# A change to a kernel

A Trainium2 kernel in raw Bass. Each change is traced through the code before it is run; then its result is given, and at the end why.

## The inputs

From the reference program:

~~~python
D_MODEL = 1024
BATCH = 1
SEQ = 1024
DEPTH = 1
DEC_BATCH = 1
DEC_SEQ = 32
PAST_LEN = 1024
CHUNK = 64
N_HEADS = 16
N_KV_HEADS = 4
HEAD_DIM = 64
GROUP = N_HEADS // N_KV_HEADS
WINDOW = 128
N_BACK_CHUNKS = WINDOW // CHUNK
D_ATTN = N_HEADS * HEAD_DIM
D_KV = N_KV_HEADS * HEAD_DIM
D_LRU = D_MODEL
N_LRU_BLOCKS = 16
LRU_BLOCK = D_LRU // N_LRU_BLOCKS
LRU_C = 8.0
LRU_CONV_W = 4
D_FF = 3 * D_MODEL
FFN_CONV_W = 3
N_BRANCH = 2
D_IN = 2 * D_LRU + D_ATTN + 2 * D_KV + N_BRANCH * D_MODEL
IN_SPLITS = [D_LRU, 2 * D_LRU, 2 * D_LRU + D_ATTN, 2 * D_LRU + D_ATTN + D_KV, 2 * D_LRU + D_ATTN + 2 * D_KV]
EPS = 1e-6
NEG = -1e30
kernel_name = "hawk_swa_sink_convffn_stream"
~~~

The reference program's inputs, by name, type and shape:

~~~text
x_prompt: float32 [1, 1024, 1024]
x_sample: float32 [1, 32, 1024]
state_lru_conv: float32 [1, 1, 3, 1024]
state_lru_h: float32 [1, 1, 1024]
cache_k: float32 [1, 1, 128, 4, 64]
cache_v: float32 [1, 1, 128, 4, 64]
state_ffn_conv: float32 [1, 1, 2, 3072]
g_mix: float32 [1, 1024]
w_in: float32 [1, 1024, 5632]
b_gate: float32 [1, 2048]
w_lru_conv: float32 [1, 4, 1024]
b_lru_conv: float32 [1, 1024]
w_lru_a: float32 [1, 16, 64, 64]
b_lru_a: float32 [1, 1024]
w_lru_i: float32 [1, 16, 64, 64]
b_lru_i: float32 [1, 1024]
lru_lambda: float32 [1, 1024]
g_q: float32 [1, 64]
g_k: float32 [1, 64]
attn_sink: float32 [1, 16]
w_br_lru: float32 [1, 1024, 1024]
w_br_attn: float32 [1, 1024, 1024]
w_out: float32 [1, 1024, 1024]
g_ffn: float32 [1, 1024]
w_up: float32 [1, 1024, 6144]
w_ffn_conv: float32 [1, 3, 3072]
b_ffn_conv: float32 [1, 3072]
w_down: float32 [1, 3072, 1024]
~~~

## The kernel

This version passes the check below. Parts that the changes do not touch are left out, as marked.

~~~python
from contextlib import ExitStack
import concourse.bass as bass
import numpy as np
from concourse import mybir
F32 = mybir.dt.float32
F32R = mybir.dt.float32r
ACT = mybir.ActivationFunctionType
ALU = mybir.AluOpType
AXX = mybir.AxisListType.X
P = 128
DM, SEQ, DSEQ, PAD = 1024, 1024, 32, 4
NH, NKV, HD, CHUNK, WIN = 16, 4, 64, 64, 128
DFF = 3 * DM
KT = DM // P
FT = DFF // P
SMP = SEQ + PAD
T = SMP + DSEQ
CHUNKS = [(0, 354), (354, 354), (708, 352)]
NC = SEQ // CHUNK
EPS = 1e-6
LRU_HIST, FFN_HIST = 3, 2
ATT_PAIRS = 3
PAIR_G1 = 2 * ATT_PAIRS
PAIR_R = PAIR_G1 + KT
PAIR_G0 = PAIR_R + KT
# ... lines 26 to 28 left out
PAIRS_PER_PART = KT + KT // 2
# ... lines 30 to 35 left out
Y_ACT = dict(G1=6 * ATT_PAIRS)
# ... lines 37 to 40 left out
START = 4
# ... lines 42 to 70 left out
def build(nc, xT, W, wab, vecs, mats, kc, vc, yT, o_lconv, o_h, o_fconv, o_kp, o_ks, o_vp, o_vs):
    ctx = ExitStack()
    with ctx:
# ... lines 74 to 86 left out
        FULL = [P, KT, T]
        x_hi, _ = place("x_hi", FULL, F32R)
        x_lo, _ = place("x_lo", FULL, F32R)
# ... lines 90 to 96 left out
        q2 = sb("q2", [P, NC + 1, 4 * CHUNK], F32, at_c + 4 * T * 4)
        qT = sb("qT", [P, 4, T], F32, at_e)
        kN = sb("kN", [P, T], F32, at_e + 4 * T * 4)
        row_bytes = (4 * T + 31) // 32 * 32
        kG = sb("kG", [P, T], F32, at_e + 4 * T * 4 + row_bytes)
        vT = sb("vT", [P, T], F32, at_e + 4 * T * 4 + 2 * row_bytes)
# ... lines 103 to 112 left out
        ident, ones, bones = mat[:, 0, :], mat[:, 1, :], mat[:, 2, :]
# ... lines 114 to 159 left out
        bank = [bankpair[b // 2][:, b % 2, :] for b in range(8)]
# ... lines 161 to 167 left out
        def row(t, k, c0, cn):
            if isinstance(k, int):
                return t[:, k, c0:c0 + cn]
            return t[:, bass.ds(k, 1), c0:c0 + cn].rearrange("p a n -> p (a n)")
# ... lines 172 to 177 left out
        s_wab = sem("lru_gate_weights_loaded")
        wx_loaded, wy_loaded = sem("wx_loaded"), sem("wy_loaded")
        wx_ready, wy_ready = sem("wx_ready"), sem("wy_ready")
        w_hi_done = sem("w_hi_done")
        x_done, y_done = sem("x_done"), sem("y_done")
        x_act, y_act = sem("x_freed_by_act"), sem("y_freed_by_act")
# ... lines 184 to 189 left out
        k_ps, k_rt, k_rdy = (sem(f"knorm_{x}") for x in ("psum", "root", "ready"))
        q_sq, q_ps, q_rt = sem("q_squares"), sem("q_sums"), sem("q_root")
        a_stg, a_S, a_stat, a_exp, a_nrm, a_T, a_ev, a_evv, a_O, a_hi, a_lo = (
            sem(f"att_{x}") for x in ("staged", "scores", "stats", "exp", "normalised", "transposed", "p_copied",
                                      "v_copied", "out", "hi", "lo"))
        r_u, r_fix, r_x0, r_xc, r_ps, r_tanh, r_sqa, r_om, r_root, r_h, r_gelu, r_z, r_hi, r_lo = (
# ... lines 196 to 200 left out
        s_out = sem("outputs_stored")
        s_own = [sem(f"own_{x}") for x in ("pool", "pe", "act")]
        block = ctx.enter_context(nc.Block())
        NB = NC + 1
        STG = 3 * NC + 5
        GEN = NC - 4
        @block.sync
        def _(sp):
# ... lines 209 to 213 left out
            sp.dma_start(w_raw[0][:, :], W[0]).then_inc(wx_loaded, 16)
            sp.dma_start(w_raw[1][:, :], W[1]).then_inc(wy_loaded, 16)
# ... lines 216 to 218 left out
            with sp.Fori(0, NPAIR - 1) as i:
                for s, (done, loaded) in enumerate(((x_done, wx_loaded), (y_done, wy_loaded))):
                    sp.wait_ge(done, i * 3 + 3)
                    sp.dma_start(w_raw[s][:, :], W[bass.ds(i * 2 + (2 + s), 1)].rearrange("a p n -> (a p) n")).then_inc(loaded, 16)
            sp.wait_ge(r_lo, START + 3 * KT)
            sp.dma_start(o_lconv, st_lconv[:, :, :, :]).then_inc(s_out, 16)
            sp.dma_start(o_h, st_h[:, :, :]).then_inc(s_out, 16)
            sp.wait_ge(f_lo, 3 * FT)
            sp.dma_start(o_fconv, st_fconv[:, :, :, :]).then_inc(s_out, 16)
            for k in range(KT):
                sp.wait_ge(x_dve if k % 2 == 0 else y_dve, (X_END if k % 2 == 0 else Y_END) - 3 * (KT // 2 - 1 - k // 2))
                sp.dma_start(yT[k], resid[:, k, :]).then_inc(s_out, 16)
# ... lines 231 to 238 stand in the diff
                    nc.gpsimd.tensor_scalar(w_hi[s][:, :], w_raw[s][:, :], 1.0, 0.0, ALU.mult, ALU.add).then_inc(w_hi_done, 1)
                    pool.wait_ge(w_hi_done, p * 2 + (s + 1))
                    nc.gpsimd.tensor_tensor(w_lo[s][:, :], w_raw[s][:, :], w_hi[s][:, :].bitcast(F32), ALU.subtract).then_inc(ready, 1)
            def norm(which):
                for n, (c0, cn) in enumerate(CHUNKS):
                    with pool.Fori(0, 2) as i:
                        for h in range(3):
                            pool.wait_ge(n_hi, i * 4 + (KT * (3 * which + n) + h + 1))
# ... lines 247 to 259 stand in the diff
                B0, p0 = NB * a, ATT_PAIRS * a
# ... lines 261 to 278 stand in the diff
                                      qT[:, :, SMP:T]).then_inc(a_stg, 1)
                nc.gpsimd.tensor_scalar(ks[0][:, 0:WIN], kcs[:, a, :], V("g_q"), 0.0, ALU.mult, ALU.add).then_inc(a_stg, 1)
# ... lines 281 to 286 stand in the diff
            with pool.Fori(0, NPAIR - PAIR_F - 1) as i:
                split(i + (PAIR_F + 1))
        @block.tensor
        def _(pe):
            def chunk(s, n, hi, lo, before=None):
                cc, cn = CHUNKS[n]
                for k in range(KT):
                    if before is not None:
                        before(k)
# ... lines 296 to 298 left out
                last.then_inc(x_done if s == 0 else y_done, 1)
            def tile(s, i, p0, hi, lo, free=None, freed=None, before=None, after=None):
                pe.wait_ge(wx_ready if s == 0 else wy_ready, i + (p0 + 1))
                for n, (c0, cn) in enumerate(CHUNKS):
                    if free is not None:
                        pe.wait_ge(free, freed + (n - 2))
                    chunk(s, n, hi, lo, None if before is None else lambda k: before(n, k))
                    if after is not None:
                        after(n)
            def loop_tiles(p0, trips, hix, lox, hiy, loy, fx, x0, fy, y0):
                with pe.Fori(0, trips) as i:
                    tile(0, i, p0, hix, lox, fx, i * 3 + x0)
                    tile(1, i, p0, hiy, loy, fy, i * 3 + y0)
            def last_row(sem_, value):
                def before(n, k):
                    if k == KT - 1:
                        pe.wait_ge(sem_, value + (n + 1))
                return before
            def normed(which):
                def before(n, k):
                    if k % 4 == 0:
                        groups = 2 * (3 * which + n) + k // 4 + 1
                        pe.wait_ge(n_lo, START + groups)
                        pe.wait_ge(n_lop, START + 3 * groups)
                return before
# ... lines 324 to 330 left out
                    if b % 3 == 0:
                        pe.wait_ge(n_dg, 3 * which + n + 1)
                    last = nc.tensor.matmul(bank[5 + n][:, off:off + P], ones, dg[:, b, :], start=True, stop=True)
                    if b % 3 == 2:
                        last.then_inc(n_bc, 1)
            pe.wait_ge(s_vec, 32)
# ... lines 337 to 363 stand in the diff
                        for u in range(units):
                            v = units * e + u
                            last = nc.tensor.matmul(bank[2 * s + v // 2][:, (v % 2) * 192:(v % 2) * 192 + keys],
                                                    qs[s][64 * e:64 * e + 64, 2 * u:2 * u + 2, :], ks[s][64 * e:64 * e + 64, 0:keys],
                                                    start=True, stop=True)
                    last.then_inc(a_S, 1)
                def groups_of(keys):
                    return [(0, min(keys, P))] + ([(P, keys - P)] if keys > P else [])
                def transposes(b, s, keys, units, staged):
                    groups = groups_of(keys)
                    pe.wait_ge(a_stg, staged)
                    pe.wait_ge(a_evv, b)
                    pe.wait_ge(a_ev, b)
                    for g, (k0, kn) in enumerate(groups):
                        nc.tensor.transpose(bank[6][0:kn, g * P:g * P + P], vs[s][:, k0:k0 + kn], ident)
                    pe.wait_ge(a_nrm, b + 1)
                    for g, (k0, kn) in enumerate(groups):
                        for v in range(2 * units):
                            last = nc.tensor.transpose(bank[4 + g][0:kn, v * P:v * P + P], pr[s][:, v, k0:k0 + kn], ident)
                    last.then_inc(a_T, 1)
                def product(b, keys, units):
                    groups = groups_of(keys)
                    pe.wait_ge(a_ev, b + 1)
                    pe.wait_ge(a_evv, b + 1)
                    pe.wait_ge(a_lo, b)
                    rows = units * P
                    for e in range(2):
                        for g, (k0, kn) in enumerate(groups):
                            last = nc.tensor.matmul(bank[7][64 * e:64 * e + 64, 0:rows], vt[g][0:kn, 64 * e:64 * e + 64],
                                                    pt[g][0:kn, e * rows:e * rows + rows], start=(g == 0), stop=(g == len(groups) - 1))
# ... lines 394 to 407 stand in the diff
                for e in range(2):
                    last = nc.tensor.matmul(bank[e][:, 0:WIN + DSEQ], qs[0][64 * e:64 * e + 64, 0:2, :],
                                            ks[0][64 * e:64 * e + 64, 0:WIN + DSEQ], start=True, stop=True)
# ... lines 411 to 424 stand in the diff
                tile(0, 0, p0 + 1, c_hi, d_lo, before=before)
                tile(1, 0, p0 + 1, x_hi, x_lo, y_act, ya + 3)
                with pe.Fori(0, KT - 3) as i:
                    tile(0, i, p0 + 2, c_hi, d_lo, x_dve, i * 3 + (xd + 3))
                    tile(1, i, p0 + 2, x_hi, x_lo, y_act, i * 3 + (ya + 6))
                tile(0, 0, p0 + KT - 1, c_hi, d_lo, x_dve, xd + 3 * (KT - 2))
                tile(1, 0, p0 + KT - 1, c_hi, d_lo, y_act, ya + 3 * (KT - 1))
            gated(PAIR_G1, "G1")
            def lru_gates(j, n):
                cn = CHUNKS[n][1]
                pe.wait_ge(r_xc, j * 3 + (n + 1))
                pe.wait_ge(r_tanh, j * 3 + (START + n))
                nc.tensor.matmul(bank[6][:, 0:cn], wabs[:, 0, :], XC[n][:, 0:cn], start=True, stop=True)
                nc.tensor.matmul(bank[7][:, 0:cn], wabs[:, 1, :], XC[n][:, 0:cn], start=True, stop=True).then_inc(r_ps, 1)
            tile(0, 0, PAIR_R, x_hi, x_lo, x_dve, X_DVE["G0"])
            tile(1, 0, PAIR_R, x_hi, x_lo, y_dve, Y_DVE["G0"])
            with pe.Fori(0, KT - 1) as j:
                tile(0, j, PAIR_R + 1, x_hi, x_lo, x_act, j * 3 + (X_ACT["R"] + 3))
# ... lines 443 to 451 stand in the diff
            loop_tiles(PAIR_O + 1, KT // 2 - 1, x_hi, x_lo, x_hi, x_lo, x_dve, X_DVE["O"] + 3, y_dve, Y_DVE["O"] + 3)
            norm_sums(1)
            with pe.Fori(0, FFN_PARTS) as f:
                pe.wait_ge(x_dve, f * DOWN + X_DVE["F"])
                pe.sem_inc(s_own[1], 1)
                with pe.Fori(0, KT) as j:
                    pair = f * PAIRS_PER_PART + j
                    tile(0, pair, PAIR_F, x_hi, x_lo, x_act, f * UP + j * 3 + X_ACT["F"], before=normed(1))
                    tile(1, pair, PAIR_F, x_hi, x_lo, y_dve, f * (UP + DOWN) + j * 3 + Y_DVE["F"])
                pe.wait_ge(f_lo, f * (3 * KT) + 3 * (KT - 1))
                pe.wait_ge(x_act, f * UP + (X_ACT["F"] + UP))
                pe.sem_inc(s_own[1], 1)
                with pe.Fori(0, KT // 2) as j:
                    pair = f * PAIRS_PER_PART + j
                    tile(0, pair, PAIR_F + KT, act_hi, act_lo, x_dve, f * DOWN + j * 3 + X_DVE["F"],
                         before=last_row(f_lo, f * (3 * KT) + 3 * (KT - 1)))
                    tile(1, pair, PAIR_F + KT, act_hi, act_lo, y_dve, f * (UP + DOWN) + j * 3 + (Y_DVE["F"] + UP))
        @block.scalar
        def _(act):
            A = nc.scalar.activation
            def wait(sem_, value):
                act.wait_ge(sem_, value)
                act.sem_inc(s_own[2], 1)
            def norm(which):
                A(warm[:, :], epsc[:, 0:1], ACT.Sqrt)
                act.wait_ge(n_ps, which + 1)
                A(nst[:, 0, :], bank[7][:, 0:2 * len(NORM_BLOCKS)], ACT.Sqrt, bias=epsc[:, 0:1], scale=1.0 / DM).then_inc(n_rt, 1)
                for n, (c0, cn) in enumerate(CHUNKS):
                    with act.Fori(0, 2) as i:
                        for h in range(4):
                            wait(n_f32, i * 4 + (KT * (3 * which + n) + h + 1))
                            A(row(x_hi, i * 4 + h, c0, cn), ntmp[h][:, 0:cn], ACT.Copy).then_inc(n_hi, 1)
            act.sem_inc(r_tanh, START)
            for k in range(KT):
                act.wait_ge(s_x[k], 16)
                A(merged[:, k, :], resid[:, k, :], ACT.Square).then_inc(n_sq, 1)
# ... lines 488 to 491 left out
            A(halfb[:, 2 * KT:4 * KT], V("b_a", 0, 2 * KT), ACT.Copy, scale=0.5)
            A(lam_t[:, 0, :], V("lam", 0, KT), ACT.Abs).then_inc(act_c, 1)
            act.wait_ge(act_c, 1)
            A(lam_t[:, 1, :], lam_t[:, 0, :], ACT.Exp, scale=-1.0).then_inc(s_exp_lam, 1)
            for a in range(2):
                p0, B0 = ATT_PAIRS * a, NB * a
                if a:
                    act.wait_ge(s_out, 16 * 4)
                for n, (c0, cn) in enumerate(CHUNKS):
# ... lines 501 to 529 stand in the diff
                    A(sm[:, 4, 0:nu], sm[:, 3, 0:nu], ACT.Exp)
                    for v in range(nu):
                        b_, c_ = (2 * s + v // 2, v % 2 * 192) if nu == 4 else (v, 0)
                        last = A(pr[s][:, v, 0:keys], bank[b_][:, c_:c_ + keys], ACT.Exp,
                                 bias=sm[:, 2, v:v + 1], scale=sm[:, 1, v:v + 1], accum_out=sm[:, 5, v:v + 1])
                    last.then_inc(a_exp, 1)
                def evac(b, keys, nu):
                    act.wait_ge(a_T, b + 1)
                    act.wait_ge(a_O, b)
                    kn = min(keys, P)
                    A(pt[0][0:kn, 0:nu * P], bank[4][0:kn, 0:nu * P], ACT.Copy).then_inc(a_ev, 1)
                def hi(b, c0, cn):
# ... lines 542 to 549 stand in the diff
                    exps(B0 + 2 + l, l, 3 * CHUNK, 4)
                with act.Fori(0, GEN // 2) as i:
                    for s in range(2):
                        evac(i * 2 + (B0 + 2 + s), 3 * CHUNK, 4)
                        hi(i * 2 + (B0 + 2 + s), i * (2 * CHUNK) + (2 + s) * CHUNK, CHUNK)
                        exps(i * 2 + (B0 + 4 + s), s, 3 * CHUNK, 4)
                evac(B0 + NC - 2, 3 * CHUNK, 4)
                hi(B0 + NC - 2, SEQ - 2 * CHUNK, CHUNK)
                exps(B0 + NC, 0, WIN + DSEQ, 2)
                evac(B0 + NC - 1, 3 * CHUNK, 4)
# ... lines 560 to 575 stand in the diff
                act.dma_start(wabs[:, :, :], src).then_inc(s_wab, 16)
            def lru_u(j):
                for n, (c0, cn) in enumerate(CHUNKS):
                    wait(x_done, j * 3 + (3 * PAIR_R + n + 1))
                    A(U[:, LRU_HIST + c0:LRU_HIST + c0 + cn], bank[n][:, 0:cn], ACT.Copy).then_inc(x_act, 1)
            def lru_x0(j):
                wait(r_fix, j + 1)
                for n, (c0, cn) in enumerate(CHUNKS):
                    A(XC[n][:, 0:cn], U[:, LRU_HIST + c0:LRU_HIST + c0 + cn], ACT.Identity,
                      bias=VD("conv_b", j), scale=VD("conv_w", j * 4 + 3)).then_inc(r_x0, 1)
            def lru_decay(j):
                for n, (c0, cn) in enumerate(CHUNKS):
                    ck = slice(c0, c0 + cn)
                    wait(r_ps, j * 3 + (n + 1))
                    A(FA[:, ck], bank[6][:, 0:cn], ACT.Tanh, bias=halfb[:, cols(j + 2 * KT, 1)], scale=0.5)
                    A(FI[:, ck], bank[7][:, 0:cn], ACT.Tanh, bias=halfb[:, cols(j + 3 * KT, 1)], scale=0.5).then_inc(r_tanh, 1)
                    wait(r_tanh, j * 3 + (START + n + 1))
                    A(row(resid, j, c0, cn), FA[:, ck], ACT.Tanh, bias=lamc[:, 0, cols(j, 1)], scale=lamc[:, 0, cols(j, 1)])
                    A(FA[:, ck], FA[:, ck], ACT.Exp, bias=lamc[:, 1, cols(j, 1)], scale=lamc[:, 1, cols(j, 1)]).then_inc(act_c, 1)
                    wait(act_c, j * 3 + (n + 2))
                    A(FS[:, ck], FA[:, ck], ACT.Square).then_inc(r_sqa, 1)
            def lru_root(j):
                act.wait_ge(r_om, j * 3 + 3)
                A(FS[:, :], FS[:, :], ACT.Sqrt, scale=0.25).then_inc(r_root, 1)
            def lru_gelu(j):
                for n, (c0, cn) in enumerate(CHUNKS):
                    wait(y_done, j * 3 + (3 * PAIR_R + n + 1))
                    A(row(sqsum, j, c0, cn), bank[3 + n][:, 0:cn], ACT.Gelu_apprx_tanh).then_inc(y_act, 1)
            def lru_hi(j):
                for n, (c0, cn) in enumerate(CHUNKS):
                    wait(r_z, j * 3 + (n + 1))
                    A(row(c_hi, j, c0, cn), FA[:, c0:c0 + cn], ACT.Copy).then_inc(r_hi, 1)
            load_wab(0)
            act.wait_ge(y_dve, Y_DVE["G0"])
# ... lines 610 to 613 left out
            with act.Fori(0, KT - 1) as j:
                wait(r_xc, j * 3 + 3)
                lru_u(j + 1)
                wait(r_lo, j * 3 + START)
                lru_decay(j)
                load_wab(j + 1)
                lru_root(j)
# ... lines 621 to 626 stand in the diff
            lru_hi(KT - 1)
            gates(PAIR_G0, 0, "G0")
            with act.Fori(0, KT - 1) as k:
                wait(m_mrg, k * 3 + 3)
                A(row(x_hi, k, 0, T), row(merged, k, 0, T), ACT.Copy, scale=0.5).then_inc(m_hi, 1)
            for n, (c0, cn) in enumerate(CHUNKS):
                act.wait_ge(m_mrg, 3 * (KT - 1) + n + 1)
                A(row(x_hi, KT - 1, c0, cn), row(merged, KT - 1, c0, cn), ACT.Copy, scale=0.5).then_inc(m_hi, 1)
            act.wait_ge(y_done, 3 * PAIR_O)
# ... lines 636 to 639 left out
            with act.Fori(0, KT // 2) as i:
                for s, (free, freed) in enumerate(((x_dve, X_DVE), (y_dve, Y_DVE))):
                    for n, (c0, cn) in enumerate(CHUNKS):
                        wait(free, i * 3 + (freed["O"] + n + 1))
                        A(row(merged, i * 2 + s, c0, cn), row(resid, i * 2 + s, c0, cn), ACT.Square).then_inc(n_sq, 1)
            norm(1)
            with act.Fori(0, FFN_PARTS) as f:
                with act.Fori(0, KT) as j:
# ... lines 648 to 650 left out
                    for n, (c0, cn) in enumerate(CHUNKS):
                        act.wait_ge(x_done, p3 + (3 * PAIR_F + n + 1))
                        A(GB[:, FFN_HIST + c0:FFN_HIST + c0 + cn], bank[n][:, 0:cn], ACT.Copy).then_inc(x_act, 1)
                    wait(f_fix, ft + 1)
                    for n, (c0, cn) in enumerate(CHUNKS):
                        wait(y_dve, used + (n - 2))
                        A(GC[n][:, 0:cn], GB[:, FFN_HIST + c0:FFN_HIST + c0 + cn], ACT.Identity,
                          bias=VD("fconv_b", ft), scale=VD("fconv_w", ft * 3 + 2)).then_inc(f_c0, 1)
                    for n, (c0, cn) in enumerate(CHUNKS):
                        wait(f_conv, ft * 3 + (n + 1))
                        A(GC[n][:, 0:cn], GC[n][:, 0:cn], ACT.Gelu_apprx_tanh).then_inc(f_gelu, 1)
                    for n, (c0, cn) in enumerate(CHUNKS):
                        wait(y_dve, used + (n + 1))
                        A(row(act_hi, j, c0, cn), GV[n][:, 0:cn], ACT.Copy).then_inc(f_hi, 1)
        @block.vector
        def _(dve):
# ... lines 667 to 671 left out
            def norm(which):
# ... lines 673 to 684 left out
                for n, (c0, cn) in enumerate(CHUNKS):
                    dve.wait_ge(n_bc, 3 * which + n + 1)
                    with dve.Fori(0, 2) as i:
                        groups = 2 * (3 * which + n)
                        for h in range(4):
                            if h < 3:
                                dve.wait_ge(n_lop, i * 3 + (START + 3 * groups + h - 2))
                            else:
                                dve.wait_ge(n_lo, i + (START + groups))
# ... lines 694 to 696 left out
                        D.tensor_tensor(row(x_lo, i * 4 + 3, c0, cn), ntmp[3][:, 0:cn],
                                        row(x_hi, i * 4 + 3, c0, cn).bitcast(F32), ALU.subtract).then_inc(n_lo, 1)
            dve.sem_inc(x_dve, 3)
            dve.sem_inc(y_dve, 3)
            dve.sem_inc(n_lo, START)
            dve.sem_inc(r_lo, START)
            D.memset(epsc[:, 0:1], EPS)
            D.memset(epsc[:, 1:2], HD * EPS).then_inc(s_eps, 1)
# ... lines 705 to 727 left out
            for a in range(2):
                p0, B0 = ATT_PAIRS * a, NB * a
                for n, (c0, cn) in enumerate(CHUNKS):
                    ck = slice(c0, c0 + cn)
                    dve.wait_ge(k_rt, 3 * a + n + 1)
# ... lines 733 to 735 left out
                last.then_inc(k_rdy, 1)
                dve.wait_ge(q_rt, a + 1)
# ... lines 738 to 741 left out
                def stats(b, s, keys, nu, r0, sink0):
                    sm = small[s]
                    dve.wait_ge(a_S, b + 1)
# ... lines 745 to 755 left out
                def normalise(b, s, keys, nu):
                    sm = small[s]
                    dve.wait_ge(a_exp, b + 1)
                    link(D.tensor_tensor(sm[:, 7, 0:nu], sm[:, 5, 0:nu], sm[:, 4, 0:nu], ALU.add))
                    link(D.reciprocal(sm[:, 7, 0:nu], sm[:, 7, 0:nu]))
                    for v in range(nu):
                        last = D.tensor_scalar(pr[s][:, v, 0:keys], pr[s][:, v, 0:keys], sm[:, 7, v:v + 1], None, ALU.mult)
                    last.then_inc(a_nrm, 1)
                def evac(b, keys, nu):
                    dve.wait_ge(a_T, b + 1)
                    dve.wait_ge(a_O, b)
                    if keys > P:
                        D.tensor_copy(pt[1][0:keys - P, 0:nu * P], bank[5][0:keys - P, 0:nu * P])
                        D.tensor_copy(vt[1][0:keys - P, :], bank[6][0:keys - P, P:2 * P])
                    kn = min(keys, P)
                    D.tensor_copy(vt[0][0:kn, :], bank[6][0:kn, 0:P]).then_inc(a_evv, 1)
                def lo(b, c0, cn):
                    dve.wait_ge(a_hi, b + 1)
# ... lines 774 to 781 stand in the diff
                    stats(B0 + 2 + l, l, 3 * CHUNK, 4, 4 * (2 + l), 4 * a)
                    lo(B0 + l, l * CHUNK, CHUNK)
                with dve.Fori(0, GEN // 2) as i:
                    ch.enter(i, 2 * 5)
                    for s in range(2):
                        evac(i * 2 + (B0 + 2 + s), 3 * CHUNK, 4)
                        normalise(i * 2 + (B0 + 3 + s), 1 - s, 3 * CHUNK, 4)
# ... lines 789 to 800 left out
            dve.wait_ge(s_out, 16 * 8)
            def joins(p0, stage, join):
                ya = Y_ACT[stage]
                dve.wait_ge(x_act, X_ACT[stage] + 3)
                with dve.Fori(0, KT - 1) as j:
                    for n in range(3):
                        dve.wait_ge(y_act, j * 3 + (ya + n - 2))
                        dve.wait_ge(x_done, j * 3 + (3 * p0 + 3 + n + 1))
                        join(j, n, XB, x_dve)
            def last_join(p0, stage, join):
                for n in range(3):
                    dve.wait_ge(y_act, Y_ACT[stage] + 3 * (KT - 2) + n + 1)
                    dve.wait_ge(y_done, 3 * (p0 + KT - 1) + n + 1)
# ... lines 814 to 820 left out
            dve.wait_ge(y_dve, Y_DVE["G0"])
            link(D.memset(U[:, 0:LRU_HIST], 0.0))
            def lru_history(j):
                dve.wait_ge(x_act, j * 3 + (X_ACT["R"] + 3))
                for r, c0 in enumerate((SEQ, T)):
                    D.tensor_copy(st_lconv[:, cols(j, 1), r, :].rearrange("p a n -> p (a n)"), U[:, c0:c0 + LRU_HIST])
                D.tensor_copy(U[:, SMP:SMP + LRU_HIST], VD("conv0", j * LRU_HIST, LRU_HIST)).then_inc(r_fix, 1)
            def lru_conv(j, n):
# ... lines 829 to 835 left out
                ins.then_inc(r_xc, 1)
            def lru_inputs(j):
                for n, (c0, cn) in enumerate(CHUNKS):
                    ck = slice(c0, c0 + cn)
                    dve.wait_ge(r_tanh, j * 3 + (START + n + 1))
                    D.scalar_tensor_tensor(FI[:, ck], FI[:, ck], 1.0, XC[n][:, 0:cn], ALU.add, ALU.mult)
                    dve.wait_ge(r_sqa, j * 3 + (n + 1))
                    D.scalar_tensor_tensor(FS[:, ck], FS[:, ck], 1.0, row(resid, j, c0, cn), ALU.add, ALU.mult).then_inc(r_om, 1)
            def lru_scan(j):
# ... lines 845 to 848 left out
                D.tensor_tensor_scan(FI[:, SMP:T], FA[:, SMP:T], FI[:, SMP:T], VD("h0", j), ALU.mult, ALU.add).then_inc(r_h, 1)
# ... lines 850 to 852 left out
                for n, (c0, cn) in enumerate(CHUNKS):
                    dve.wait_ge(y_act, j * 3 + (Y_ACT["R"] + n + 1))
                    D.tensor_tensor(FA[:, c0:c0 + cn], FI[:, c0:c0 + cn], row(sqsum, j, c0, cn), ALU.mult).then_inc(r_z, 1)
            def lru_lo(j):
                for n, (c0, cn) in enumerate(CHUNKS):
                    dve.wait_ge(r_hi, j * 3 + (n + 1))
                    D.tensor_tensor(row(d_lo, j, c0, cn), FA[:, c0:c0 + cn], row(c_hi, j, c0, cn).bitcast(F32),
                                    ALU.subtract).then_inc(r_lo, 1)
# ... lines 861 to 887 left out
            for n, (c0, cn) in enumerate(CHUNKS):
                dve.wait_ge(m_hi, KT + n)
                D.scalar_tensor_tensor(row(x_lo, KT - 1, c0, cn), row(merged, KT - 1, c0, cn), 0.5,
                                       row(x_hi, KT - 1, c0, cn).bitcast(F32), ALU.mult, ALU.subtract).then_inc(m_lo, 1)
# ... lines 892 to 894 left out
            with dve.Fori(0, KT // 2) as i:
                for s, (done, free) in enumerate(((x_done, x_dve), (y_done, y_dve))):
                    for n, (c0, cn) in enumerate(CHUNKS):
                        dve.wait_ge(done, i * 3 + (3 * PAIR_O + n + 1))
                        D.tensor_tensor(row(resid, i * 2 + s, c0, cn), bank[3 * s + n][:, 0:cn], row(sqsum, i * 2 + s, c0, cn),
                                        ALU.add).then_inc(free, 1)
                        dve.wait_ge(n_sq, i * 6 + (KT + 3 * s + n + 1))
                        dve.wait_ge(n_acc, i * 6 + (KT + 3 * s + n - 2))
                        D.tensor_tensor(nacc[:, c0:c0 + cn], nacc[:, c0:c0 + cn], row(merged, i * 2 + s, c0, cn), ALU.add).then_inc(n_acc, 1)
            norm(1)
            link(D.memset(GB[:, 0:FFN_HIST], 0.0))
            with dve.Fori(0, FFN_PARTS) as f:
                ch.enter(f, 3 * KT)
                with dve.Fori(0, KT) as j:
# ... lines 909 to 911 left out
                    dve.wait_ge(x_act, f * UP + j * 3 + (X_ACT["F"] + 3))
                    for r, c0 in enumerate((SEQ, T)):
                        D.tensor_copy(st_fconv[:, bass.ds(ft, 1), r, :].rearrange("p a n -> p (a n)"), GB[:, c0:c0 + FFN_HIST])
                    D.tensor_copy(GB[:, SMP:SMP + FFN_HIST], VD("fconv0", ft * FFN_HIST, FFN_HIST)).then_inc(f_fix, 1)
# ... lines 916 to 923 left out
                    for n, (c0, cn) in enumerate(CHUNKS):
                        dve.wait_ge(f_gelu, ft * 3 + (n + 1))
                        dve.wait_ge(y_done, p3 + (3 * PAIR_F + n + 1))
# ... lines 927 to 933 left out
                with dve.Fori(0, KT // 2) as i:
                    for s, (done, free) in enumerate(((x_done, x_dve), (y_done, y_dve))):
                        for n, (c0, cn) in enumerate(CHUNKS):
                            dve.wait_ge(done, f * (3 * PAIRS_PER_PART) + i * 3 + (3 * (PAIR_F + KT) + n + 1))
                            D.tensor_tensor(row(resid, i * 2 + s, c0, cn), row(resid, i * 2 + s, c0, cn), bank[3 * s + n][:, 0:cn],
                                            ALU.add).then_inc(free, 1)
# ... lines 940 to 944 left out
def kernel(**inputs):
# ... lines 946 to 951 left out
    rows = cat([np.arange(HD) + HD * h for h in order])
    w_in = x["w_in"][0]
    u, y, q, k, v, g0, g1 = np.split(w_in, np.cumsum([DM, DM, DM, NKV * HD, NKV * HD, DM]), axis=1)
    q = _tiles(q[:, rows])
    k, v, u, y, g0, g1 = (_tiles(w) for w in (k, v, u, y, g0, g1))
    br_l, br_a = _tiles(x["w_br_lru"][0]), _tiles(x["w_br_attn"][0][rows])
    out = _tiles(x["w_out"][0])
    gate, up = (_tiles(w) for w in np.split(x["w_up"][0], 2, axis=1))
# ... lines 960 to 966 stand in the diff
    for j in range(KT):
        slots += [u[j], y[j]]
    slots += gated(g0, br_l)
    slots += list(out)
    for f in range(FFN_PARTS):
        for j in range(KT):
            slots += [gate[KT * f + j], up[KT * f + j]]
        slots += list(down[f])
    W = np.stack(slots)
# ... lines 976 to 1025 left out
~~~

## The check

Each version is built for the chip and then run in the instruction-level simulator with its race detector on. The run must end, and the outputs must be finite and agree with the reference within bounds. A version can fail by a data race, a semaphore race, a deadlock, NaN or inf, wrong values, a read of memory that it has not written, or a refusal by the build. The simulator fills memory that was never written with NaN and refuses most reads of bytes that still belong to an earlier tile. The race detector takes semaphore waits and drains, with what follows from them, as order. Queue order serves between TensorE's matmuls and transposes, except in the row-tile case below; on another engine it does not order a compute instruction's write after an earlier compute instruction's read, whatever the distance. It also counts as data races, when nothing orders them, two engines on one PSUM bank and 32-partition quadrant, reads included; two matmuls from different row tiles of one tiling mode into one bank and quadrant; and two Pool instructions in which different Q7 cores both read or both write the same 16 partitions, the cores being counted from each operand's start partition. A wait on an engine's compute instruction covers its earlier compute instructions. Most reads of SBUF or PSUM bytes last written under another tensor's name are refused, padding included.

## Change 1, to the kernel above

~~~diff
--- before.py
+++ after.py
@@ -231,8 +231,9 @@
             sp.wait_ge(s_out, 16 * (8 + 3 + KT))
         @block.gpsimd
         def _(pool):
-            def split(p):
-                for s, (loaded, ready) in enumerate(((wx_loaded, wx_ready), (wy_loaded, wy_ready))):
+            def split(p, slots=(0, 1)):
+                for s in slots:
+                    loaded, ready = ((wx_loaded, wx_ready), (wy_loaded, wy_ready))[s]
                     pool.wait_ge(loaded, p * 16 + 16)
                     if not isinstance(p, int):
                         pool.sem_inc(s_own[0], 1)
@@ -247,13 +248,10 @@
                             pool.sem_inc(s_own[0], 1)
                             nc.gpsimd.tensor_tensor(row(x_lo, i * 4 + h, c0, cn), ntmp[h][:, 0:cn],
                                                     row(x_hi, i * 4 + h, c0, cn).bitcast(F32), ALU.subtract).then_inc(n_lop, 1)
-            def stage(b, s, q0, k0, keys):
-                if b is not None:
-                    pool.wait_ge(a_S, b - 1)
+            def stage_qk(s, q0, k0, keys):
                 nc.gpsimd.tensor_copy(qs[s][:, :, :], qT[:, :, cols(q0, CHUNK)]).then_inc(a_stg, 1)
                 nc.gpsimd.tensor_copy(ks[s][:, 0:keys], kG[:, cols(k0, keys)]).then_inc(a_stg, 1)
-                if b is not None:
-                    pool.wait_ge(a_T, b - 1)
+            def stage_v(s, k0, keys):
                 nc.gpsimd.tensor_copy(vs[s][:, 0:keys], vT[:, cols(k0, keys)]).then_inc(a_stg, 1)
             pool.sem_inc(n_lop, START)
             for a in range(2):
@@ -261,18 +259,25 @@
                 if a == 0:
                     split(0)
                     norm(0)
-                for p in range(p0 + 1, p0 + ATT_PAIRS + 1):
+                for p in range(p0 + 1, p0 + ATT_PAIRS):
                     split(p)
                 pool.wait_ge(k_rdy, a + 1)
                 pool.wait_ge(x_act, 3 * (p0 + ATT_PAIRS))
+                pool.wait_ge(y_act, 3 * (p0 + ATT_PAIRS - 1))
+                for b in range(2):
+                    stage_qk(b, b * CHUNK, 0, (b + 1) * CHUNK)
+                split(p0 + ATT_PAIRS, (0,))
+                pool.wait_ge(y_act, 3 * (p0 + ATT_PAIRS) - 2)
+                for b in range(2):
+                    stage_v(b, 0, (b + 1) * CHUNK)
                 pool.wait_ge(y_act, 3 * (p0 + ATT_PAIRS))
-                if a:
-                    pool.wait_ge(a_O, B0)
-                stage(None, 0, 0, 0, CHUNK)
-                stage(None, 1, CHUNK, 0, 2 * CHUNK)
                 with pool.Fori(0, (NC - 2) // 2) as i:
                     for s in range(2):
-                        stage(i * 2 + (B0 + 2 + s), s, i * (2 * CHUNK) + (2 + s) * CHUNK, i * (2 * CHUNK) + s * CHUNK, 3 * CHUNK)
+                        k0 = i * (2 * CHUNK) + s * CHUNK
+                        pool.wait_ge(a_S, i * 2 + (B0 + 1 + s))
+                        stage_qk(s, k0 + 2 * CHUNK, k0, 3 * CHUNK)
+                        pool.wait_ge(a_T, i * 2 + (B0 + 1 + s))
+                        stage_v(s, k0, 3 * CHUNK)
                 pool.wait_ge(a_T, B0 + NC - 1)
                 pool.wait_ge(s_cache, 32)
                 nc.gpsimd.tensor_copy(qs[0][:, 0:2, :].rearrange("p a b -> p (a b)").rearrange("p (a b) -> p a b", b=DSEQ),
@@ -281,6 +286,7 @@
                 nc.gpsimd.tensor_copy(ks[0][:, WIN:WIN + DSEQ], kG[:, SMP:T]).then_inc(a_stg, 1)
                 nc.gpsimd.tensor_copy(vs[0][:, 0:WIN], vcs[:, a, :]).then_inc(a_stg, 1)
                 nc.gpsimd.tensor_copy(vs[0][:, WIN:WIN + DSEQ], vT[:, SMP:T]).then_inc(a_stg, 1)
+                split(p0 + ATT_PAIRS, (1,))
             with pool.Fori(0, PAIR_F - 2 * ATT_PAIRS) as i:
                 split(i + (2 * ATT_PAIRS + 1))
             norm(1)
@@ -337,27 +343,8 @@
             norm_sums(0)
             for a in range(2):
                 p0, B0, G0 = ATT_PAIRS * a, NB * a, STG * a
-                if a:
-                    pe.wait_ge(a_lo, B0)
-                tile(0, 0, p0, x_hi, x_lo, before=None if a else normed(0))
-                tile(1, 0, p0, x_hi, x_lo)
-                pe.wait_ge(x_act, 3 * (p0 + 1))
-                for n, (c0, cn) in enumerate(CHUNKS):
-                    if n == 2:
-                        pe.wait_ge(k_rt, 3 * a + 1)
-                    nc.tensor.matmul(bank[6 + n % 2][:, 0:cn], bones, kG[:, c0:c0 + cn], start=True, stop=True).then_inc(k_ps, 1)
-                loop_tiles(p0 + 1, ATT_PAIRS - 1, x_hi, x_lo, x_hi, x_lo, x_act, 3 * p0 + 3, y_act, 3 * p0 + 3)
-                pe.wait_ge(q_sq, 4 * (a + 1))
-                pe.wait_ge(k_rt, 3 * (a + 1))
-                for c in range(NC):
-                    for u in range(2):
-                        nc.tensor.matmul(bank[7][:, 4 * c + u:4 * c + u + 3:2], q2[:, c, 2 * u * CHUNK:2 * (u + 1) * CHUNK],
-                                         bones[:, HD - 1:HD + 1], start=True, stop=True)
-                nc.tensor.matmul(bank[7][:, 4 * NC:4 * NC + 2], q2[:, NC, 0:4 * DSEQ], bones[:, HD - 1:HD + 1],
-                                 start=True, stop=True).then_inc(q_ps, 1)
-                pe.wait_ge(q_rt, a + 1)
                 def scores(b, s, keys, units, staged, first=False):
-                    pe.wait_ge(a_stg, staged - 1)
+                    pe.wait_ge(a_stg, staged)
                     if not first:
                         pe.wait_ge(a_exp, b)
                     for e in range(2):
@@ -394,14 +381,46 @@
                     last.then_inc(a_O, 1)
                 scores(0, 0, CHUNK, 2, G0 + 3, True)
                 scores(0, 1, 2 * CHUNK, 2, G0 + 6, True)
+                if a == 0:
+                    tile(0, 0, p0, x_hi, x_lo, before=normed(0))
+                else:
+                    pe.wait_ge(a_lo, B0)
+                def k_sums(n):
+                    c0, cn = CHUNKS[n]
+                    pe.wait_ge(x_act, 3 * p0 + n + 1)
+                    if n == 2:
+                        pe.wait_ge(k_rt, 3 * a + 1)
+                    nc.tensor.matmul(bank[6 + n % 2][:, 0:cn], bones, kG[:, c0:c0 + cn], start=True, stop=True).then_inc(k_ps, 1)
+                tile(1, 0, p0, x_hi, x_lo, after=k_sums)
+                tile(0, 0, p0 + 1, x_hi, x_lo, x_act, 3 * p0 + 3)
+                tile(1, 0, p0 + 1, x_hi, x_lo, y_act, 3 * p0 + 3)
+                tile(0, 0, p0 + 2, x_hi, x_lo, x_act, 3 * p0 + 6)
+                def beside_v(n):
+                    if n == 0:
+                        pe.wait_ge(q_sq, 4 * (a + 1))
+                        pe.wait_ge(k_rt, 3 * (a + 1))
+                        for c in range(NC):
+                            for u in range(2):
+                                nc.tensor.matmul(bank[7][:, 4 * c + u:4 * c + u + 3:2], q2[:, c, 2 * u * CHUNK:2 * (u + 1) * CHUNK],
+                                                 bones[:, HD - 1:HD + 1], start=True, stop=True)
+                        nc.tensor.matmul(bank[7][:, 4 * NC:4 * NC + 2], q2[:, NC, 0:4 * DSEQ], bones[:, HD - 1:HD + 1],
+                                         start=True, stop=True).then_inc(q_ps, 1)
+                    elif n == 1:
+                        scores(0, 0, CHUNK, 2, G0 + 2, True)
+                    else:
+                        pe.wait_ge(y_act, 3 * p0 + 7)
+                        scores(0, 1, 2 * CHUNK, 2, G0 + 4, True)
+                tile(1, 0, p0 + 2, x_hi, x_lo, y_act, 3 * p0 + 6, after=beside_v)
+                pe.wait_ge(y_act, 3 * p0 + 9)
+                pe.wait_ge(q_rt, a + 1)
                 for l in range(2):
-                    transposes(B0 + l, l, (l + 1) * CHUNK, 2, G0 + 3 + 3 * l)
-                    scores(B0 + l + 1, l, 3 * CHUNK, 2, G0 + 9 + 3 * l)
+                    transposes(B0 + l, l, (l + 1) * CHUNK, 2, G0 + 5 + l)
+                    scores(B0 + l + 1, l, 3 * CHUNK, 2, G0 + 8 + 3 * l)
                     product(B0 + l, (l + 1) * CHUNK, 2)
                 with pe.Fori(0, GEN // 2) as i:
                     for s in range(2):
                         transposes(i * 2 + (B0 + 2 + s), s, 3 * CHUNK, 2, i * 6 + (G0 + 9 + 3 * s))
-                        scores(i * 2 + (B0 + 3 + s), s, 3 * CHUNK, 2, i * 6 + (G0 + 15 + 3 * s))
+                        scores(i * 2 + (B0 + 3 + s), s, 3 * CHUNK, 2, i * 6 + (G0 + 14 + 3 * s))
                         product(i * 2 + (B0 + 2 + s), 3 * CHUNK, 2)
                 transposes(B0 + NC - 2, 0, 3 * CHUNK, 2, G0 + 3 * NC - 3)
                 pe.wait_ge(a_stg, G0 + STG - 2)
@@ -411,14 +430,22 @@
                 last.then_inc(a_S, 1)
                 product(B0 + NC - 2, 3 * CHUNK, 2)
                 transposes(B0 + NC - 1, 1, 3 * CHUNK, 2, G0 + 3 * NC)
-                product(B0 + NC - 1, 3 * CHUNK, 2)
-                transposes(B0 + NC, 0, WIN + DSEQ, 1, G0 + STG)
-                product(B0 + NC, WIN + DSEQ, 1)
+                def last_blocks(n):
+                    if n == 0:
+                        product(B0 + NC - 1, 3 * CHUNK, 2)
+                        transposes(B0 + NC, 0, WIN + DSEQ, 1, G0 + STG)
+                    elif n == 1:
+                        product(B0 + NC, WIN + DSEQ, 1)
+                pe.wait_ge(a_exp, B0 + NB)
+                tile(0, 0, p0 + ATT_PAIRS, x_hi, x_lo, after=last_blocks)
             pe.wait_ge(a_lo, 2 * NB)
-            def gated(p0, stage, after=None, before=None):
+            def gated(p0, stage, between=None, second=None, before=None):
                 xa, ya, xd = X_ACT[stage], Y_ACT[stage], X_DVE[stage]
-                tile(0, 0, p0, x_hi, x_lo, x_act, xa, after=after)
-                tile(1, 0, p0, x_hi, x_lo, y_act, ya)
+                if stage != "G1":
+                    tile(0, 0, p0, x_hi, x_lo, x_act, xa)
+                if between is not None:
+                    between()
+                tile(1, 0, p0, x_hi, x_lo, y_act, ya, before=second)
                 pe.wait_ge(x_act, xa + 3)
                 if before is not None:
                     pe.wait_ge(r_lo, START + 3 * (KT - 1))
@@ -443,9 +470,13 @@
                 pe.wait_ge(s_wab, j * 16 + 16)
                 lru_gates(j, 0)
                 tile(1, j, PAIR_R + 1, x_hi, x_lo, y_act, j * 3 + (Y_ACT["R"] + 3), after=lambda n: n < 2 and lru_gates(j, n + 1))
-            pe.wait_ge(s_wab, 16 * KT)
-            lru_gates(KT - 1, 0)
-            gated(PAIR_G0, "G0", after=lambda n: n < 2 and lru_gates(KT - 1, n + 1), before=last_row(r_lo, START + 3 * (KT - 1)))
+            def gates_first():
+                pe.wait_ge(s_wab, 16 * KT)
+                lru_gates(KT - 1, 0)
+            def gates_later(n, k):
+                if (n, k) in ((0, KT // 2), (1, 0)):
+                    lru_gates(KT - 1, n + 1)
+            gated(PAIR_G0, "G0", gates_first, gates_later, last_row(r_lo, START + 3 * (KT - 1)))
             pe.wait_ge(m_lo, KT - 1)
             tile(0, 0, PAIR_O, x_hi, x_lo, x_dve, X_DVE["O"], before=last_row(m_lo, KT - 1))
             tile(1, 0, PAIR_O, x_hi, x_lo, y_dve, Y_DVE["O"])
@@ -501,29 +532,28 @@
                     act.wait_ge(x_done, 3 * p0 + n + 1)
                     A(kN[:, c0:c0 + cn], bank[n][:, 0:cn], ACT.Copy)
                     A(kG[:, c0:c0 + cn], bank[n][:, 0:cn], ACT.Square).then_inc(x_act, 1)
-                for n, (c0, cn) in enumerate(CHUNKS):
-                    act.wait_ge(y_done, 3 * p0 + n + 1)
+                def q_out(r_):
+                    pair = p0 + (r_ + 1) // 2
+                    s, done, free = (1, y_done, y_act) if r_ % 2 == 0 else (0, x_done, x_act)
+                    for n, (c0, cn) in enumerate(CHUNKS):
+                        act.wait_ge(done, 3 * pair + n + 1)
+                        A(qT[:, r_, c0:c0 + cn], bank[3 * s + n][:, 0:cn], ACT.Copy).then_inc(free, 1)
+                    act.wait_ge(free, 3 * pair + 3)
+                    A(q2[:, 0:NC, r_ * CHUNK:(r_ + 1) * CHUNK], qT[:, r_, 0:SEQ].rearrange("p (c n) -> p c n", n=CHUNK), ACT.Square)
+                    A(q2[:, NC, r_ * DSEQ:(r_ + 1) * DSEQ], qT[:, r_, SMP:T], ACT.Square).then_inc(q_sq, 1)
+                def v_out(n):
+                    c0, cn = CHUNKS[n]
+                    act.wait_ge(y_done, 3 * (p0 + 2) + n + 1)
                     A(vT[:, c0:c0 + cn], bank[3 + n][:, 0:cn], ACT.Copy).then_inc(y_act, 1)
+                q_out(0)
                 for n, (c0, cn) in enumerate(CHUNKS):
                     act.wait_ge(k_ps, 3 * a + n + 1)
                     A(nrs[:, c0:c0 + cn], bank[6 + n % 2][:, 0:cn], ACT.Sqrt, bias=epsc[:, 0:1], scale=1.0 / HD).then_inc(k_rt, 1)
-                with act.Fori(0, ATT_PAIRS - 1) as i:
-                    for s, (done, free) in enumerate(((x_done, x_act), (y_done, y_act))):
-                        for n, (c0, cn) in enumerate(CHUNKS):
-                            wait(done, i * 3 + (3 * p0 + 3 + n + 1))
-                            A(row(qT, i * 2 + s, c0, cn), bank[3 * s + n][:, 0:cn], ACT.Copy).then_inc(free, 1)
-                        wait(free, i * 3 + (3 * p0 + 6))
-                        A(q2[:, 0:NC, bass.ds(i * (2 * CHUNK) + s * CHUNK, CHUNK)],
-                          row(qT, i * 2 + s, 0, SEQ).rearrange("p (c n) -> p c n", n=CHUNK), ACT.Square)
-                        A(q2[:, NC, bass.ds(i * (2 * DSEQ) + s * DSEQ, DSEQ)], row(qT, i * 2 + s, SMP, DSEQ), ACT.Square).then_inc(q_sq, 1)
+                for r_ in range(1, 4):
+                    q_out(r_)
+                v_out(0)
                 act.wait_ge(q_ps, a + 1)
                 A(rq[:, :], bank[7][:, 0:4 * NC + 2], ACT.Sqrt, bias=epsc[:, 1:2]).then_inc(q_rt, 1)
-                act.wait_ge(k_rdy, a + 1)
-                act.wait_ge(y_act, 3 * (p0 + 1))
-                act.dma_start(o_kp[a], kN[:, SEQ - WIN:SEQ]).then_inc(s_out, 16)
-                act.dma_start(o_ks[a], kN[:, SMP:T]).then_inc(s_out, 16)
-                act.dma_start(o_vp[a], vT[:, SEQ - WIN:SEQ]).then_inc(s_out, 16)
-                act.dma_start(o_vs[a], vT[:, SMP:T]).then_inc(s_out, 16)
                 def exps(b, s, keys, nu):
                     act.wait_ge(a_stat, b + 1)
                     sm = small[s]
@@ -542,8 +572,16 @@
                     wait(a_O, b + 1)
                     A(c_hi[:, 4 * a:4 * a + 4, cols(c0, cn)], bank[7][:, 0:4 * cn].rearrange("p (a b) -> p a b", b=cn),
                       ACT.Copy).then_inc(a_hi, 1)
+                v_out(1)
                 exps(B0, 0, CHUNK, 4)
+                v_out(2)
                 exps(B0 + 1, 1, 2 * CHUNK, 4)
+                act.wait_ge(k_rdy, a + 1)
+                act.wait_ge(y_act, 3 * (p0 + 3))
+                act.dma_start(o_kp[a], kN[:, SEQ - WIN:SEQ]).then_inc(s_out, 16)
+                act.dma_start(o_ks[a], kN[:, SMP:T]).then_inc(s_out, 16)
+                act.dma_start(o_vp[a], vT[:, SEQ - WIN:SEQ]).then_inc(s_out, 16)
+                act.dma_start(o_vs[a], vT[:, SMP:T]).then_inc(s_out, 16)
                 for l in range(2):
                     evac(B0 + l, (l + 1) * CHUNK, 4)
                     hi(B0 + l, l * CHUNK, CHUNK)
@@ -560,16 +598,18 @@
                 hi(B0 + NC - 1, SEQ - CHUNK, CHUNK)
                 evac(B0 + NC, WIN + DSEQ, 2)
                 hi(B0 + NC, SMP, DSEQ)
-            def gates(p0, half0, stage):
+            def first_gate(p0, half0):
                 for n, (c0, cn) in enumerate(CHUNKS):
                     act.wait_ge(x_done, 3 * p0 + n + 1)
                     A(GG[n][:, 0:cn], bank[n][:, 0:cn], ACT.Tanh, bias=halfb[:, half0:half0 + 1], scale=0.5).then_inc(x_act, 1)
+            def gates(p0, half0, stage):
                 with act.Fori(0, KT - 1) as i:
                     for n, (c0, cn) in enumerate(CHUNKS):
                         wait(y_done, i * 3 + (3 * p0 + n + 1))
                         wait(x_dve, i * 3 + (X_DVE[stage] + n + 1))
                         A(GG[n][:, 0:cn], bank[3 + n][:, 0:cn], ACT.Tanh, bias=halfb[:, bass.ds(i + (half0 + 1), 1)],
                           scale=0.5).then_inc(y_act, 1)
+            first_gate(PAIR_G1, KT)
             gates(PAIR_G1, KT, "G1")
             def load_wab(j):
                 src = wab[j] if isinstance(j, int) else wab[bass.ds(j, 1)].rearrange("a p m n -> (a p) m n")
@@ -621,6 +661,8 @@
                 lru_x0(j + 1)
                 lru_gelu(j + 1)
                 lru_hi(j)
+            act.wait_ge(r_xc, 3 * KT)
+            first_gate(PAIR_G0, 0)
             act.wait_ge(r_lo, START + 3 * (KT - 1))
             lru_decay(KT - 1)
             lru_root(KT - 1)
@@ -774,8 +816,8 @@
                     D.tensor_tensor(d_lo[:, 4 * a:4 * a + 4, cols(c0, cn)], bank[7][:, 0:4 * cn].rearrange("p (a b) -> p a b", b=cn),
                                     c_hi[:, 4 * a:4 * a + 4, cols(c0, cn)].bitcast(F32), ALU.subtract).then_inc(a_lo, 1)
                 stats(B0, 0, CHUNK, 4, 0, 4 * a)
+                normalise(B0, 0, CHUNK, 4)
                 stats(B0 + 1, 1, 2 * CHUNK, 4, 4, 4 * a)
-                normalise(B0, 0, CHUNK, 4)
                 for l in range(2):
                     evac(B0 + l, (l + 1) * CHUNK, 4)
                     normalise(B0 + l + 1, 1 - l, (l + 2) * CHUNK, 4)
@@ -960,7 +1002,7 @@
     down = [_tiles(w) for w in np.split(x["w_down"][0], FFN_PARTS, axis=0)]
     slots = []
     for a in range(2):
-        slots += [k[a], v[a], *q[4 * a:4 * a + 4]]
+        slots += [k[a], *q[4 * a:4 * a + 4], v[a]]
     def gated(g, b):
         return [g[0], g[1]] + [w for j in range(KT - 2) for w in (b[j], g[j + 2])] + [b[KT - 2], b[KT - 1]]
     slots += gated(g1, br_a)
~~~

### Trace

1. The diff, in its order.
- Pool `split(p, slots=(0, 1))`: may split one weight slot; touches `w_hi`, `w_lo`, `wx_ready`/`wy_ready`.
- Pool `stage` becomes `stage_qk` (two `a_stg`) and `stage_v` (one `a_stg`), with waits moved to the callers; buffers `qs`, `ks`, `vs`.
- Pool attention body: Q/K of blocks 0 and 1 staged early, `split` of pair `p0 + ATT_PAIRS` cut in two, the `a_O` wait dropped.
- PE, first hunk: the K/V tiles, K sums, Q tiles and Q sums are removed from the top of the `a` loop; `scores` waits for `staged` instead of `staged - 1`.
- PE, second hunk: tiles with callbacks `k_sums` and `beside_v` are inserted; staged counts change; banks 0 to 7.
- PE, third and fourth hunks: `last_blocks` beside the x tile of pair `p0 + ATT_PAIRS`; `gated` gets `between` and `second`; `gates_first`, `gates_later`.
- ACT: `q_out`, `v_out`, moved output DMAs, `first_gate`.
- DVE: `normalise(B0, ...)` moves before `stats(B0 + 1, ...)`.
- Host: V's weight goes last in each attention group.

2. Weight slots. The slots are now k, q0, q1, q2, q3, v, so pair 0 is (k, q0), pair 1 is (q1, q2), pair 2 is (q3, v). In `q_out`, r=0 gives pair p0, slot y; r=1 gives pair p0+1, slot x; r=2 gives pair p0+1, slot y; r=3 gives pair p0+2, slot x. `v_out` reads pair p0+2, slot y. The host order and the readers agree.

3. Counts of `a_stg`. Early staging gives four (Q/K of blocks 0 and 1), then two for V, so 6. The loop has 7 trips of two blocks at three each, 42, reaching 48. The tail is one `qs` copy, two `ks`, two `vs`, so 53. `STG = 3 * NC + 5 = 53`. No preset of `a_stg` is needed for this sum. The new expected values fit: block 0 needs `G0 + 2`, block 1 `G0 + 4`, V of 0 and 1 `G0 + 5` and `G0 + 6`, block 2's Q/K `G0 + 8`.

4. Now PE's actual order for a=0. The second PE hunk begins with context lines that carry no minus sign:
`last.then_inc(a_O, 1)`
`scores(0, 0, CHUNK, 2, G0 + 3, True)`
`scores(0, 1, 2 * CHUNK, 2, G0 + 6, True)`
and only then the added `if a == 0:` with `tile(0, 0, p0, ...)`. Are they really kept? The header says `-394,14 +381,46`. The old side has 14 lines with three removed, so 11 are context, both `scores` calls among them. The added lines number 35: 4 for the first tile branch, 6 for `k_sums`, 4 tiles, 10 through the Q sums, 5 for the other branches, 3 for the last tile and its waits, and 3 replacement calls. 11 + 35 = 46. The two calls therefore remain, and the same two blocks also appear inside `beside_v` with `G0 + 2` and `G0 + 4`.

5. Trace of PE at a=0 after `norm_sums(0)`. The definitions of `scores`, `transposes`, `product` issue nothing. The first instruction is from the retained call: `pe.wait_ge(a_stg, staged)` with `staged = 0 + 3`, so a wait for 3. No attention projection tile has been issued: the old tiles stood before the `scores` definition and are removed there, and the new ones stand after these calls.

6. Can another engine raise `a_stg` to 3? The printed increments of `a_stg` are all on Pool: `stage_qk`, `stage_v` and the tail copies. The first is behind `pool.wait_ge(k_rdy, a + 1)` and `pool.wait_ge(x_act, 3 * (p0 + ATT_PAIRS))`, that is `x_act >= 9`. `k_rdy` comes from DVE after `dve.wait_ge(k_rt, 3 * a + n + 1)`. `k_rt` comes from ACT after `act.wait_ge(k_ps, 3 * a + n + 1)`. `k_ps` comes from PE's `k_sums`, which is the `after` of `tile(1, 0, p0, ...)`, later in PE's program than the waiting call. The circle is closed: PE waits on Pool, Pool on DVE, DVE on ACT, ACT on PE.

7. Does Pool even reach that wait? It does `split(0)`, `norm(0)`, then `split(1)` and `split(2)`. `split(1)` has its weights from the two preloads at the sync engine's start or from the loop, where `sp.wait_ge(done, i * 3 + 3)` needs `x_done >= 3`. The body left out at SP lines 216 to 218 does not matter: `x_done` rises only with PE's `chunk`. Pool stalls at or before `k_rdy`, whichever comes first. ACT also stops at `act.wait_ge(x_done, 3 * p0 + n + 1)`, a wait for 1, which no PE tile has met. The stall needs no particular timing.

8. Could the wait be satisfied by lines left out? An unseen preset of `a_stg` would have to be at least 3 for the first call. Step 3 shows the staged total is already `STG` with no preset, and the final wait `G0 + STG` counts exactly the printed copies; a preset would let every transpose run ahead of its staging. The old constants `G0 + 3` for the first block agree with three copies. An initial value is therefore contradicted by the printed counts.

9. Even past block 0, the second retained call waits for 6, which also needs both `stage_v` copies behind `pool.wait_ge(y_act, 3 * (p0 + ATT_PAIRS) - 2)`, that is 7. `y_act` reaches 7 only after V's first chunk, from the pair p0+2 tile on PE, again later. The circle would close there too.

10. The remaining places, briefly. `last_blocks` runs after chunks 0 and 1 of the G1 tile in banks 0 and 1, with `pe.wait_ge(a_exp, B0 + NB)` ahead of it, so ACT has read the last scores before those banks are overwritten. DVE's maxima from those banks precede `a_stat`, which ACT awaits before `exps`.

11. `gated` skips its first tile only for `"G1"`, whose tile was issued at the end of a=1 by `tile(0, 0, p0 + ATT_PAIRS, ...)` with p0 = 3, pair 6, and `PAIR_G1 = 6`. For a=0 the same line gives pair 3, which is a=1's K tile; `else: pe.wait_ge(a_lo, B0)` issues no second copy. The counts hold. `gates_later(n, k)` has the two arguments that `tile` passes through `before(n, k)`.

12. Build questions. `k_sums`, `beside_v` and `last_blocks` take the `n` that `after(n)` hands over, and `k_sums` defines `c0, cn = CHUNKS[n]` inside. The retained `scores` calls use names defined above them. No printed line gives an illegal operand, so the build has no printed cause to refuse for another reason; if the builder looks for cycles it meets the one of step 6.

13. Does any failure come earlier in execution? Ahead of the wait, PE runs only the unchanged `norm_sums(0)`; Pool runs `split` with both slots, as before, and `norm(0)`; ACT and DVE run their unchanged openings. The altered staging, `q_out`, `v_out` and bank reuse all lie behind the stall and are never reached.

14. Weighing. The fault met first, and on every schedule, is PE's wait for `a_stg >= 3` placed ahead of the tiles that lead to any `a_stg` increment. The duplicated scores would also raise `a_S` twice too often, but nothing gets that far. The forecast is a hang.

Verdict before the run: it deadlocks (chance of passing: 2 in 100).

### Result

The version deadlocked.

~~~text
DeadlockException: Deadlock detected!
simulate(): machine quiescent with 69 timeline(s) still parked — deadlock:
  core 0 I-369: parked on SemWait { wait: SyncWait { sync_type: semaphore, id: 113, ant_name: Some("wx_loaded"), wait_mode: sem_ge_imm, wait_value: Some(32), wait_reg: None }, receive_overhead_ns: 35 }
  core 0 I-4822: parked on SemWait { wait: SyncWait { sync_type: semaphore, id: 118, ant_name: Some("x_done"), wait_mode: sem_ge_imm, wait_value: Some(1), wait_reg: None }, receive_overhead_ns: 8 }
[cut]
~~~

## Trying a fix

Steps 5 to 7 found this: PE waits for a_stg >= 3 before any tile. The cut message shows its ends: Pool's split(1) wants wx_loaded at 32 and ACT's first K copy wants x_done at 1. The two retained scores calls must go, since beside_v already issues both blocks.

~~~diff
--- before.py
+++ after.py
@@ -380,6 +380,4 @@
                                                     pt[g][0:kn, e * rows:e * rows + rows], start=(g == 0), stop=(g == len(groups) - 1))
                     last.then_inc(a_O, 1)
-                scores(0, 0, CHUNK, 2, G0 + 3, True)
-                scores(0, 1, 2 * CHUNK, 2, G0 + 6, True)
                 if a == 0:
                     tile(0, 0, p0, x_hi, x_lo, before=normed(0))
~~~

PE now issues the K tile first, so x_done rises and weight loads, k_ps, k_rdy and staging follow. Score calls per half are 2 + 2 + 12 + 1 = 17 = NB, matching a_S, and the staged counts end at 53. The printed bank waits hold. The remaining risk is a fault the stall hid: the earlier first_gate writes to GG and the earlier staging depend on placements that are left out. Chance of passing: 84 in 100.

The patched version passed the check.

The run confirms that deleting both calls ends the stall and that nothing it hid fails the check; the patched version was not run on a chip. The patch cures the fault and gives up nothing of the change: both blocks' scores still run inside `beside_v`. No other place needs mending. The new staging, `last_blocks` and `first_gate` passed only together, so no run tested one of them alone, and the forecast's doubt about left-out placements caused no failure.

## Why change 1 failed

The deciding rule comes from the code: an engine's waits stop its later instructions, so a wait placed ahead of the tiles cannot ask for a count that only those tiles lead to. In the kernel before the change, the same calls stood after the tiles and the Q sums, and Pool's staging of blocks 0 and 1 waited for nothing that PE issued behind them. A chip would hang too: the Trainium skill's page on debugging hangs lists unsatisfiable semaphore waits as a cause.

The trace in hindsight. The forecast was right. Step 4 found the two retained calls by counting the hunk, 11 + 35 = 46, and the deadlock shows that no preset of `a_stg` let PE past both calls, which is less than step 8's claim that there is none. Step 7 says "`split(1)` has its weights from the two preloads" or from the loop: false for the preloads, since `W[0]` and `W[1]` are pair 0, and pair 1 comes from the loop's first trip, after `x_done >= 3`. That gives a shorter circle, from PE through Pool and SP, that stops Pool before `k_rdy`. Step 10's claim on DVE's maxima rests on left-out lines, and its "G1 tile" holds for a=1 only: at a=0 `last_blocks` runs beside the K tile of a=1, as step 11 has it. The second fault of step 14, two extra `a_S` increments in each pass of `a`, goes with the same deletion and is absent from the patched version.

To carry over. When a change moves work later in one engine's program, check the context lines left at the old place: a kept wait ahead of the moved producer can need, through other engines, what that producer makes.
